# A change to a kernel

A Trainium2 kernel in raw Bass. Each change is traced through the code before it is run; then its result is given, and at the end why.

## The inputs

From the reference program:

~~~python
D_MODEL = 1024
BATCH = 1
SEQ = 256
DEPTH = 2
N_HEADS = 8
N_KV_HEADS = 2
HEAD_DIM = 64
GQA_GROUP = N_HEADS // N_KV_HEADS
ATTN_WIDTH = N_HEADS * HEAD_DIM
KV_WIDTH = N_KV_HEADS * HEAD_DIM
WINDOW = 128
BLOCK = 128
ROPE_THETA = 500000.0
ROT_DIM = HEAD_DIM // 4
POOL_SIZES = (2, 4, 8, 16)
POOL_WIDTH = D_MODEL // 2
POOL_GROUP = POOL_WIDTH // len(POOL_SIZES)
N_BRANCHES = 2
IN_WIDTH = ATTN_WIDTH + 2 * KV_WIDTH + POOL_WIDTH + N_BRANCHES * D_MODEL
D_FF = 2816
EPS = 1e-6
SSD_D_INNER = D_MODEL
SSD_HEADDIM = 64
SSD_HEADS = SSD_D_INNER // SSD_HEADDIM
SSD_GROUPS = 2
SSD_HPG = SSD_HEADS // SSD_GROUPS
SSD_STATE = 128
SSD_CONV = 4
SSD_CHUNK = 128
SSD_CONV_DIM = SSD_D_INNER + 2 * SSD_GROUPS * SSD_STATE
RET_HEADS = 4
RET_QK_DIM = 128
RET_HEAD_V = D_MODEL // RET_HEADS
RET_CHUNK = 128
ROPE_BASE = 10000.0
ATT_Q_HEADS = 16
ATT_KV_HEADS = 2
ATT_GROUP = ATT_Q_HEADS // ATT_KV_HEADS
ATT_HEAD_DIM = D_MODEL // ATT_Q_HEADS
ATT_BLOCK = 128
REL_BUCKETS = 32
def setup_inputs(seed=0):
    out = dict(first_inputs(seed))
    for name, value in second_inputs(seed + 1).items():
        if name != "x":
            out[name + "_2"] = value
    return out
def setup_inputs(seed=0):
    import zlib
    import numpy as np
    out = dict(_drawn_inputs(seed))
    spreads = {}
    factors = {'b_gate': 5.766, 'attn_sink': 8.0, 'attn_sinks_2': 6.973}
    for name, (base, spread) in spreads.items():
        noise = np.random.default_rng([zlib.crc32(name.encode()), seed]).standard_normal(out[name].shape)
        drawn = base * np.exp(spread * noise) if base else spread * noise
        out[name] = __import__('jax').numpy.asarray(drawn.astype(out[name].dtype))
    for name, factor in factors.items():
        out[name] = (out[name] * factor).astype(out[name].dtype)
    return out
~~~

## The kernel

This version passes the check below. Parts that the changes do not touch are left out, as marked.

~~~python
from contextlib import ExitStack
import numpy as np
import concourse.bass as bass
from concourse import mybir
ALU = mybir.AluOpType
ACT = mybir.ActivationFunctionType
AX = mybir.AxisListType
F32 = mybir.dt.float32
F32R = mybir.dt.float32r
ds = bass.ds
P = 128
EPS = 1e-6
SLOTS = 4
RAWS = 5
UNIT = 2048
NARROW = 256
PIECES = 8
class Table:
    def __init__(self, n, rounds):
        self.n, self.at, self.total = n, {}, [0] * n
        for uses in rounds:
            k = 0
            for name, places in uses:
                if isinstance(places, int):
                    places = [(k + i) % n for i in range(places)]
                for i, place in enumerate(places):
                    self.total[place] += 1
                    self.at[name, i] = (place, self.total[place])
                k = places[-1] + 1
    def use(self, name, i=0):
        return self.at[name, i]
MIXER_UNITS = (21, 56)
# ... lines 33 to 39 stand in the diff
SPLITS = (
    [("mixp", 2), ("turn_y", 4)],
    [("turn_r", 4), ("turn_s", 4), ("turn_y", 4)],
)
# ... lines 44 to 50 stand in the diff
KV = 272
HEADS = (0, 3, 6, 9, 12, 14, 16)
def tables(depth):
    def every(of):
        return [[((b, l, name), n) for name, n in of[b]] for b in range(2) for l in range(depth)]
    norms = []
    for b in range(2):
# ... lines 58 to 66 left out
    chunks = Table(2, every(CHUNKS))
    last = {}
# ... lines 69 to 72 left out
    return dict(
        last=last,
        work=Table(4, every(WORK)),
        split=Table(1, every(SPLITS)),
        chunks=chunks,
# ... lines 78 to 81 left out
def build(nc, a):
    depth, dm, d_ff = a["ffn1_w1"].shape
    kd = dm // P
# ... lines 85 to 102 left out
    with ExitStack() as ctx:
        def sb(name, shape, dt=F32):
            return ctx.enter_context(nc.sbuf_tensor(name, shape, dt))
        def sem(name):
            return ctx.enter_context(nc.semaphore(name))
        w_hi = sb("w_hi", [P, SLOTS, UNIT], F32R)
        raw = sb("raw", [P, RAWS, UNIT])
        w_lo = nc.alloc_sbuf_tensor_at("w_lo", [P, RAWS, UNIT], F32R, offset=nc.sbuf_base - RAWS * UNIT * 4)
# ... lines 111 to 116 stand in the diff
        ident = sb("ident", [P, P])
        field = sb("field", [P, 14400])
        vec = sb("vec", [P, 100])
        row = sb("row", [P, 64])
        bias = sb("bias", [P, 2, dm])
        final_gain = sb("final_gain", [P, kd])
        causal = sb("causal", [P, 3 * P])
        rope1 = sb("rope1", [P, 2, 2, 16])
        blk = sb("blk", [P, 5632])
        sm = sb("sm", [P, 512])
        post = sb("post", [P, dm])
        sq = sb("sq", [P, 8])
        ms = sb("ms", [P, 8])
        rs = sb("rs", [P, 2])
# ... lines 131 to 144 left out
        decay = blk[:, 0:1024].rearrange("p (h q) -> p h q", h=4)
        rope2 = blk[:, 1024:1536].rearrange("p (r s n) -> p r s n", r=2, s=2)
        rel_bias = blk[:, 1536:5632].rearrange("p (h k) -> p h k", h=16)
        work = [ctx.enter_context(nc.psum_tensor(f"work{i}", [P, 512], F32)) for i in range(4)]
        acc = [ctx.enter_context(nc.psum_tensor(f"acc{i}", [P, 512], F32)) for i in range(4)]
        def view(at, *shape):
            n = int(np.prod(shape))
            assert at + n <= 14400
            names = "abcd"[:len(shape)]
            return field[:, at:at + n].rearrange(f"p ({' '.join(names)}) -> p {' '.join(names)}",
                                                 **dict(zip(names, shape)))
        A = dict(
# ... lines 157 to 159 left out
            qT=view(7168, 8, 2 * P), e=lambda g, r, hp: view(9216 + 512 * (4 * r + hp), 2, 2 * P), pooled=view(13312, 4, 2 * P),
            rope=view(9216, 2, 2, 160),
        )
        probs_t = lambda hp: view(7168 + 512 * hp, 4, P)
        mixed2 = view(0, 2, dm)
        R = dict(qk=view(2048, 2, dm), v=view(4096, 2, dm), g=view(6144, 2, dm), qT=view(8192, 8, 2 * P),
                 w=view(10240, 4, 3 * P), rope=(view(8192, 8, P), view(9216, 8, P)))
        def places(g, r, hp):
            if g:
                at = 5120 + 512 * hp if r else 4096 + 256 * hp
            elif r:
                at = 10240 + 512 * hp if hp < 3 else 2048
# ... lines 172 to 179 stand in the diff
                 y=view(7168, 2, dm))
        heads16 = lambda at: sm[:, at:at + 32].rearrange("p (r h) -> p r h", r=2)
        dt_x, dt_e, dt_z, dt_z2, dt_q, dt, da = (heads16(96 + 32 * i) for i in range(7))
        dt_abs = heads16(480)
        factors = sm[:, 320:352]
        starts = heads16(224)
# ... lines 186 to 195 left out
        raw_loaded = [sem(f"raw_loaded{s}") for s in range(RAWS)]
        hi_split = [sem(f"hi_split{s}") for s in range(SLOTS)]
        unit_split = [sem(f"unit_split{s}") for s in range(SLOTS)]
        unit_used = [sem(f"unit_used{s}") for s in range(SLOTS)]
        work_filled = [sem(f"work_filled{i}") for i in range(4)]
        work_read = [sem(f"work_read{i}") for i in range(4)]
# ... lines 202 to 214 left out
        chunk_read = [sem(f"chunk_read{i}") for i in range(2)]
        exponents_bounded = sem("exponents_bounded")
        dve_step = sem("dve_step")
        rows_ready = sem("rows_ready")
        tops_ready = sem("tops_ready")
        probs_ready = sem("probs_ready")
# ... lines 221 to 226 stand in the diff
        out_hi = sem("out_hi")
        out_split = sem("out_split")
        gate_ready = sem("gate_ready")
        mixed_ready = sem("mixed_ready")
        table_ready = sem("table_ready")
        scratch_stored = sem("scratch_stored")
# ... lines 233 to 274 left out
        def count(kind, block, l, name, i=0):
            return T[kind].use((block, l, name), i)
        def unit_count(pos):
            return pos % SLOTS, pos // SLOTS + 1
# ... lines 279 to 282 left out
        def used_count(pos, r=1):
            slot, n = unit_count(pos)
            return slot, n * 2 + (r + 1)
# ... lines 286 to 301 left out
        def norm_count(block, l, name, r=0):
            return count("norms", block, l, name, r)[1]
        def squared_count(block, l, name, r=0):
            return count("squares", block, l, name, r)[1]
        def mean_count(block, l, name, r=0):
# ... lines 307 to 309 left out
        def chunk_count(block, l, name, i=0, r=1):
# ... lines 311 to 314 left out
        def events(block, l, per, k):
            return l * per[block] + (per[0] * depth if block else 0) + k
        PASSES, ROWS, GATES = (1, 2), (0, 2), (8, 12)
# ... lines 318 to 323 left out
        def _(sp):
            def load(pos, parts):
                at, _ = raw_count(pos)
                if pos >= RAWS:
                    slot, n = used_count(pos - RAWS)
                    sp.wait_ge(unit_used[slot], n)
                for dst, src in parts(raw[:, at, :]):
                    sp.dma_start(dst, src).then_inc(raw_loaded[at], 16)
            def rows(name, l, k0, n, c0, cols):
                w = a[name].rearrange("l (t p) n -> l p t n", p=P)
                return w[l, :, k0:k0 + n, c0:c0 + cols]
            def gate_up(block, name, l, j, k0):
                wg, wu, off, _ = w_f[block, name]
# ... lines 337 to 347 left out
            def small(block, l, name):
# ... lines 349 to 363 left out
                sp.dma_start(row[:, 0:w.shape[1]], w[ds(l, 1), :].partition_broadcast(P)).then_inc(vec_loaded, 16)
# ... lines 365 to 396 left out
            def whole(name, l, k0, c0, cols=512, kts=4):
                def parts(dst):
                    d = dst[:, 0:kts * cols].rearrange("p (t n) -> p t n", t=kts)
                    n = kts // 2
                    return tuple((d[:, i * n:(i + 1) * n, :], rows(name, l, k0 + i * n, n, c0, cols)) for i in (1, 0))
                return parts
# ... lines 403 to 417 left out
            def mixer2(l):
                m = first_unit[1, l, "m"]
                at = iter(range(m, m + 56))
                def chunks(name, c0, n, k0=0, col=lambda c: c):
                    for c in range(n):
                        for k in (0, 4):
                            load(next(at), whole(name, l, k0 + k, c0 + 512 * c))
                def branch(i, between=lambda: None):
                    w = a["w_branch_2"].rearrange("l m (t p) n -> l m p t n", p=P)
                    for c in range(2):
                        for k in (0, 4):
# ... lines 429 to 432 left out
                            load(next(at), parts)
                            between()
                            between = lambda: None
                chunks("w_in_2", 2576, 2)
                small(1, l, "m")
                for k in (0, 4):
                    def parts(dst, k=k):
                        d = dst[:, 0:4 * KV].rearrange("p (t n) -> p t n", t=4)
# ... lines 441 to 447 stand in the diff
                branch(1)
                chunks("w_in_2", 6928 + 2 * dm, 2)
                chunks("w_in_2", 1024, 3)
                def again():
                    pair, n = chunk_count(1, l, "gate_r", 1)
                    sp.wait_ge(chunk_read[pair], n)
                    sp.dma_start(bias[:, 0, :], a["b_gate_2"][ds(l, 1), 0:dm].partition_broadcast(P)) \
                        .then_inc(bias_loaded[0], 16)
                branch(2, again)
                chunks("w_in_2", 0, 2)
                chunks("w_in_2", 6928, 2)
# ... lines 459 to 496 left out
        def _(pool):
# ... lines 498 to 502 left out
            def row_scale(block, l, name, r):
                n = norm_count(block, l, name, r)
                pool.wait_ge(squared, squared_count(block, l, name, r))
                if (block, l, name) == (1, 0, "pre_f1"):
                    nc.gpsimd.tensor_scalar(ms[:, 4 + r:5 + r], ms[:, r:r + 1], EPS, sq[:, 4 + r:5 + r], ALU.mult,
                                            ALU.add).then_inc(eps_added, 1)
# ... lines 509 to 516 left out
            def inverse(block, l, g, r):
                n = events(block, l, [2 * n for n in PASSES], 2 * g + r + 1)
                pool.wait_ge(probs_ready, 4 * n)
                nc.gpsimd.tensor_tensor(total[:, r, :], total[:, r, :], sink_e[:, r, :], ALU.add).then_inc(totals_added, 1)
# ... lines 521 to 554 left out
        def _(pe):
            for s in range(SLOTS):
                pe.sem_inc(unit_used[s], 2)
# ... lines 558 to 569 left out
            def turn(block, l, name, src, pairs, wait):
                for i in pairs:
# ... lines 572 to 574 left out
                    transposes(bank, src, 2 * i * P).then_inc(work_filled[bank], 1)
            def turned(block, l, name, i):
                bank, n = count("work", block, l, name, i)
                pe.wait_ge(work_read[bank], n + 1)
            def turn_h(stage, r):
                banks = turn_banks(stage, r)
                for pair in range(4):
# ... lines 582 to 586 left out
                    for t in range(2):
                        kt = 2 * pair + t
# ... lines 589 to 591 left out
            def first_chunk(stage, pos, out, early=lambda: None):
                turn_at = 4 if not stage else 6
                for r in range(2):
                    for q in range(2):
                        slot, n = unit_count(pos + q)
                        if stage or r:
                            pe.wait_ge(unit_split[slot], n + 1)
                        for t in range(4):
                            kt = 4 * q + t
                            if not stage and r == 0 and t == 0:
                                pe.wait_ge(first_split, q + 1)
                            if not stage and r == 0 and t == 2:
                                pe.wait_ge(unit_split[slot], n + 1)
                            if r == 0 and kt == turn_at:
                                turn_h(stage, 1)
                            if kt % 2 == 0:
                                pe.wait_ge(xt_ready, turn_count(stage, r, kt // 2))
                            last = product(xt_hi, xt_lo, kt, r, pos + q, t * 512, 512, out(r), kt == 0, kt == kd - 1)
                        last.then_inc(unit_used[slot], 1)
            def ffn(block, name, l):
# ... lines 612 to 615 left out
                def gate_up_rows(pos, j, q, r):
                    slot, n = unit_count(pos + q)
                    pe.wait_ge(unit_split[slot], n + 1)
                    if q == 0:
                        pe.wait_ge(hidden_ready, hidden_before + (j * 2 + (r + 1)))
                    for t in range(4):
                        kt = 4 * q + t
                        last = product(xt_hi, xt_lo, kt, r, pos + q, t * 512, 512, work[2 + r][:, :],
                                       kt == 0, kt == kd - 1)
                    last.then_inc(unit_used[slot], 1)
# ... lines 626 to 639 left out
                def down(pos, step, r, k0=0, first=False, end=False):
                    slot, n = unit_count(pos)
                    pe.wait_ge(unit_split[slot], n + 1)
# ... lines 643 to 646 left out
                    down_part(pos, r, 1, k0, first, end).then_inc(unit_used[slot], 1)
# ... lines 648 to 681 left out
                down_part(u + 3 * steps - 1, 1, 1, 2, end=True).then_inc(unit_used[slot], 1)
            def part(block, l, name, i, q, pos, r, x, kts=4, cols=512, units=2, turn_name=None):
                pair, n = count("chunks", block, l, name, i)
                if q == 0:
                    pe.wait_ge(chunk_read[pair], n * 2 - 1 + r)
                slot, nu = unit_count(pos)
                pe.wait_ge(unit_split[slot], nu + 1)
                for t in range(kts):
                    kt = kts * q + t
                    if turn_name and r == 0 and kt % 2 == 0:
                        turned(block, l, turn_name, kt // 2)
# ... lines 693 to 698 stand in the diff
                        part(block, l, name, i, q, pos, r, x, kts, cols, len(units), turn_name)
            def project_out(block, l, pos):
                def rows(c, q, r, turn_name=None):
                    u = pos + 2 * q + c
                    slot, nu = unit_count(u)
                    pe.wait_ge(unit_split[slot], nu + 1)
                    if q == 0:
                        pair, n = T["last"][block, l][r]
                        pe.wait_ge(chunk_read[pair], n + c + 1)
                    for t in range(4):
                        kt = 4 * q + t
                        if turn_name and kt % 2 == 0:
                            turned(block, l, turn_name, kt // 2)
                        last = product(yt_hi, yt_lo, kt, r, u, t * 512, 512, acc[2 * r + c][:, :], kt == 0, kt == kd - 1)
                    last.then_inc(unit_used[slot], 1)
# ... lines 714 to 723 left out
            def fill(block, l, name, i=0):
                bank, n = count("work", block, l, name, i)
                pe.wait_ge(work_read[bank], n)
                return work[bank], work_filled[bank]
            def scores(block, l, g, r, q, k):
                cols = P * key_tiles(block, r)
# ... lines 730 to 741 left out
            def probs_turned(block, l, g, r, e):
                nk = key_tiles(block, r)
                for hp in range(4):
                    bank, filled = fill(block, l, f"probsT{g}{r}", hp)
                    pe.wait_ge(probs_scaled, events(block, l, [8 * n for n in PASSES], 8 * g + 4 * r + hp + 1))
# ... lines 747 to 751 left out
            def values(block, l, g, r, e, v, kv):
                nk = key_tiles(block, r)
                pair, n = count("chunks", block, l, f"pv{g}")
                pe.wait_ge(chunk_read[pair], n * 2)
# ... lines 756 to 773 left out
            def mixer1(l):
# ... lines 775 to 777 left out
                pair, _ = count("chunks", 0, l, "q")
                def rows(name, i, q, r):
                    part(0, l, name, i, q, m + {"gate": 5 + 2 * i, "gate_b": 11, "br_p": 13 + i, "br_a": 15 + i}[name] + q, r,
                         upper if name == "br_a" else yt if name == "br_p" else xt, units=1 if name[:2] == "br" else 2)
                def both(name, i, q):
                    for r in range(2):
                        rows(name, i, q, r)
# ... lines 785 to 788 left out
                pe.wait_ge(blk_loaded, events(0, l, (48, 48), 48))
                pair, n = chunk_count(0, l, "p")
                pe.wait_ge(chunk_read[pair], n)
# ... lines 792 to 827 left out
                pe.wait_ge(chunk_read[pair], n)
# ... lines 829 to 833 left out
            def mixer2(l):
                m = first_unit[1, l, "m"]
                xt, yt = (xt_hi, xt_lo), (yt_hi, yt_lo)
                def chunk(name, c, first, x=xt, turn_name=None, **kw):
                    project(1, l, name, c, (m + first, m + first + 1), x, turn_name=turn_name, **kw)
                def transposed(name, src, tiles, k0=0):
                    for i in range(tiles // 2):
                        bank, n = count("work", 1, l, name, k0 + i)
                        pe.wait_ge(work_read[bank], n)
                        transposes(bank, src, 2 * i * P).then_inc(work_filled[bank], 1)
                def half(name, c, q, first, r, x=xt, turn_name=None):
                    part(1, l, name, c, q, m + first + q, r, x, turn_name=turn_name)
                def both(name, c, q, first, x=xt, turn_name=None):
                    for r in range(2):
                        half(name, c, q, first, r, x, turn_name)
                pair, _ = count("chunks", 1, l, "rqk")
# ... lines 850 to 857 stand in the diff
                half("rv", 0, 0, 10, 1)
                for i in range(4):
                    bank, filled = fill(1, l, "decay", i)
                    turned(1, l, "rqkT", i // 2)
                    turned(1, l, "rqkT", 2 + i // 2)
                    nc.tensor.matmul(bank[:, 0:2 * P], R["qT"][:, 4 + i, 0:P], R["qT"][:, i, :], start=True, stop=True)
# ... lines 864 to 879 stand in the diff
                    probs_turned(1, l, g, r, B["e"])
                def gather(g, r):
                    values(1, l, g, r, B["e"], B["v"], lambda hp: g)
                attend(0, 0)
                chunk("rg", 0, 14)
                for c in range(2):
                    pair, n = chunk_count(1, l, "rv", c)
                    pe.wait_ge(chunk_read[pair], n)
                for i in range(4):
                    r, hp = divmod(i, 2)
                    bank, filled = fill(1, l, "ret", i)
# ... lines 891 to 907 left out
                turn(1, l, "turn_r", R["g"], range(4), lambda i: pe.wait_ge(ret_ready, l + 1))
# ... lines 909 to 935 left out
                def turn_xbc(pairs):
                    for i in pairs:
                        bank, n = count("work", 1, l, "xbcT", i)
                        pe.wait_ge(work_read[bank], n)
                        transposes(bank, S["rows"], 2 * i * P).then_inc(work_filled[bank], 1)
# ... lines 941 to 943 left out
                pe.wait_ge(chunk_read[pair], n)
                turn_xbc(range(4))
                pair, n = chunk_count(1, l, "pv1")
                pe.wait_ge(chunk_read[pair], n)
# ... lines 948 to 976 left out
                def weigh(hd):
                    pair, n = count("chunks", 1, l, "ys", hd // 8)
                    if hd % 8 == 0:
                        pe.wait_ge(chunk_read[pair], n * 2)
# ... lines 981 to 1015 left out
        def _(act):
# ... lines 1017 to 1041 left out
            def squares(src, k, to):
                for r in range(2):
                    last = nc.scalar.activation(to[:, r * dm:(r + 1) * dm], src[:, r, :], ACT.Square,
                                                scale=dm ** -0.5, accum_out=sq[:, k + r:k + r + 1])
# ... lines 1046 to 1049 left out
            def square_out(stage, pos, r):
                slot, n = used_count(pos, r)
                summed, m = half_count(stage, r)
                for c in range(2):
# ... lines 1054 to 1058 left out
                    nc.scalar.activation(junk[:, i * half:(i + 1) * half], acc[i][:, :], ACT.Square,
                                         scale=dm ** -0.5, accum_out=sq[:, i:i + 1]).then_inc(out_squared, 1)
# ... lines 1061 to 1075 left out
            def turn_hi_rows(stage, r, pairs):
                g = gain(stages[stage][2])
                banks = turn_banks(stage, r)
                for pair in pairs:
                    act.wait_ge(h_turned, turn_count(stage, r, pair))
                    for t in range(2):
                        kt = 2 * pair + t
# ... lines 1083 to 1085 left out
            def silu(u, j, r):
                slot, n = used_count(u + 3 * j if j else u + 1, r)
                act.wait_ge(unit_used[slot], n)
                nc.scalar.activation(act_gate[:, r, :], work[2 + r][:, 0:NARROW], ACT.Silu,
                                     scale=rs[:, r:r + 1]).then_inc(silu_ready, 1)
# ... lines 1091 to 1192 left out
            def take(block, l, name, i, pos, parts, func=ACT.Copy):
                pair, _ = count("chunks", block, l, name, i)
                for r in range(2):
                    slot, n = used_count(pos, r)
                    act.wait_ge(unit_used[slot], n)
                    for cols, dst in parts:
                        last = nc.scalar.activation(dst(r), acc[2 * pair + r][:, cols], func, scale=rs[:, r:r + 1])
                    last.then_inc(chunk_read[pair], 1)
            def copy_bank(block, l, name, i, dst):
                bank, n = count("work", block, l, name, i)
                act.wait_ge(work_filled[bank], n)
                nc.scalar.copy(dst, work[bank][:, :].rearrange("p (t n) -> p t n", t=2)).then_inc(work_read[bank], 1)
            def gate(block, l, name, i, g, k):
                pair, _ = count("chunks", block, l, name, i)
                for r in range(2):
                    act.wait_ge(chunk_read[pair], chunk_count(block, l, name, i, r)[1])
                    nc.scalar.activation(g[:, r, :], g[:, r, :], ACT.Tanh, scale=0.5).then_inc(gate_ready, 1)
            def softmax(block, l, g, r, e):
                cols = P * key_tiles(block, r)
                act.wait_ge(tops_ready, events(block, l, [2 * n for n in PASSES], 2 * g + r + 1))
                nc.scalar.activation(sink_e[:, r, :], sink_e[:, r, :], ACT.Exp)
                for i in range(4):
                    for j in range(2):
                        piece, n = e(g, r, i)[:, j, 0:cols], 4 * (i // 2) + i % 2 + 2 * j
# ... lines 1217 to 1219 left out
            def scale_probs(block, l, g, r, e):
                act.wait_ge(inv_ready, events(block, l, [2 * n for n in PASSES], 2 * g + r + 1))
                for i in range(4):
                    for j in range(2):
                        piece, n = e(g, r, i)[:, j, 0:P * key_tiles(block, r)], 4 * (i // 2) + i % 2 + 2 * j
                        last = nc.scalar.activation(piece, piece, ACT.Copy, scale=inv[:, r, n:n + 1])
                    last.then_inc(probs_scaled, 1)
            def values_high(block, l, g):
                pair, _ = count("chunks", block, l, f"pv{g}")
                for c in range(2):
                    act.wait_ge(pv_done, events(block, l, [4 * n for n in PASSES], 4 * g + 2 + c + 1))
                    nc.scalar.copy(yt_hi[:, 4 + 2 * c:6 + 2 * c, :], acc[2 * pair + c][:, :].rearrange("p (t n) -> p t n", t=2)) \
                        .then_inc(out_hi, 1)
            def copy_probs(block, l, g, r, e):
                n = 2 * P * key_tiles(block, r)
                for hp in range(4):
                    bank, m = count("work", block, l, f"probsT{g}{r}", hp)
                    act.wait_ge(work_filled[bank], m)
                    nc.scalar.copy(e(g, r, hp).rearrange("p s n -> p (s n)"), work[bank][:, 0:n]).then_inc(work_read[bank], 1)
# ... lines 1239 to 1241 left out
                def through(u):
                    while at[0] <= m + u:
                        split(at[0])
                        at[0] += 1
# ... lines 1246 to 1280 left out
            def mixer2(l):
# ... lines 1282 to 1287 left out
                def through(u):
                    ahead(m + u + 1 - at[0])
                def rows(name, c, last, dst, func=ACT.Copy):
                    take(1, l, name, c, m + last, [(slice(0, 512), lambda r: dst[:, r, c * 512:(c + 1) * 512])], func)
                ahead(1)
                act.wait_ge(rs_ready, norm_count(1, l, "pre_m", 1))
                rows("rqk", 0, 1, R["qk"])
                through(5)
                rows("rqk", 1, 3, R["qk"])
                through(6)
# ... lines 1298 to 1315 stand in the diff
                softmax(1, l, 0, 0, B["e"])
                act.wait_ge(dt_abs_ready, l + 1)
                nc.scalar.activation(dt_e[:, :, :], dt_abs[:, :, :], ACT.Exp, scale=-1.0)
                nc.scalar.activation(a_exp, row[:, 16:32], ACT.Exp).then_inc(dt_exp_ready, 1)
                through(17)
                scale_probs(1, l, 0, 0, B["e"])
                rows("rg", 0, 15, R["g"], ACT.Silu)
                through(19)
                rows("rg", 1, 17, R["g"], ACT.Silu)
                copy_probs(1, l, 0, 0, B["e"])
                through(21)
                softmax(1, l, 0, 1, B["e"])
# ... lines 1328 to 1336 left out
                for c in range(2):
                    act.wait_ge(pv_done, events(1, l, [4 * n for n in PASSES], 2 + c + 1))
                    nc.scalar.copy(B["oT"][:, 2 * c:2 * c + 2, :], acc[2 * pair + c][:, :].rearrange("p (t n) -> p t n", t=2)) \
                        .then_inc(chunk_read[pair], 1)
# ... lines 1341 to 1350 left out
                act.wait_ge(unit_used[slot], n)
                pair, n = chunk_count(1, l, "pv0")
                act.wait_ge(chunk_read[pair], n)
                nc.scalar.copy(yt_hi[:, 0:4, :], B["oT"]).then_inc(out_hi, 1)
# ... lines 1355 to 1367 left out
                def take_xbc(i):
                    bank, n = count("work", 1, l, "xbcT", i)
                    act.wait_ge(work_filled[bank], n)
# ... lines 1371 to 1373 left out
                    nc.scalar.copy(S["padded"][:, 2 * i:2 * i + 2, 3:2 * P + 3],
                                   work[bank][:, :].rearrange("p (t n) -> p t n", t=2)).then_inc(work_read[bank], 1)
# ... lines 1376 to 1388 left out
                act.wait_ge(unit_used[slot], n)
# ... lines 1390 to 1410 left out
                def decays(i):
# ... lines 1412 to 1414 left out
                    nc.scalar.activation(x, x, ACT.Relu, scale=-1.0).then_inc(exponents_bounded, 1)
# ... lines 1416 to 1419 left out
                    nc.scalar.activation(w, x, ACT.Exp, scale=-1.0).then_inc(decay_ready, 1)
                bank, n = count("work", 1, l, "acs")
                act.wait_ge(work_read[bank], n + 1)
# ... lines 1423 to 1451 left out
        def _(dve):
# ... lines 1453 to 1459 left out
            def split(pos):
# ... lines 1461 to 1464 left out
                at, _ = raw_count(pos)
# ... lines 1466 to 1473 left out
            def turn_lo(block, l, name, pairs, hi, lo, k0, scale):
                for i in pairs:
                    bank, _ = count("work", block, l, name, i)
# ... lines 1477 to 1484 left out
            def turn_lo_rows(stage, r, pairs):
                g = gain(stages[stage][2])
                banks = turn_banks(stage, r)
                for pair in pairs:
                    dve.wait_ge(xt_hi_ready, turn_count(stage, r, pair))
                    for t in range(2):
                        kt, k = 2 * pair + t, slice(r * P, (r + 1) * P)
# ... lines 1492 to 1502 left out
            def add(stage, pos, r, by, signal):
# ... lines 1504 to 1543 left out
            def enter(stage, end=None, by=0.5):
# ... lines 1545 to 1566 left out
                elif end == "final":
                    dve.wait_ge(final_loaded, 16)
                    nc.vector.tensor_tensor(vec[:, 0:kd], vec[:, 0:kd], final_gain[:, :], ALU.mult).then_inc(gain_scaled, 1)
# ... lines 1570 to 1590 left out
            def ffn(block, name, l):
# ... lines 1592 to 1617 left out
                for j in range(steps - 2):
                    hidden_halves(j)
                    split(u + 5 + 3 * j)
                    if j == 2 and stage == 0:
                        dve.wait_ge(table_ready, 1)
                        nc.vector.tensor_tensor(field[0:16, 5000:5384], work[1][0:16, 0:3 * P], field[0:16, 4600:4984],
                                                ALU.add).then_inc(table_ready, 1)
# ... lines 1625 to 1652 left out
            def add_bias(block, l, name, i, pos, g, slot_, c, rows=range(2)):
                pair, _ = count("chunks", block, l, name, i)
                for r in rows:
                    slot, n = used_count(pos, r)
                    dve.wait_ge(unit_used[slot], n)
                    nc.vector.scalar_tensor_tensor(g[:, r, :], acc[2 * pair + r][:, :], rs[:, r:r + 1],
                                                   bias[:, slot_, c * half:(c + 1) * half], ALU.mult, ALU.add) \
                        .then_inc(chunk_read[pair], 1)
            def place_k(kk, k):
                for r in range(2):
# ... lines 1663 to 1676 stand in the diff
                settle()
                mark(nc.vector.tensor_tensor(top[:, r, :], top[:, r, :], sink, ALU.max))
                settle()
                mark(nc.vector.tensor_scalar(minus_top[:, r, :], top[:, r, :], -1.0, None, ALU.mult))
                settle()
                nc.vector.tensor_tensor(sink_e[:, r, :], sink, top[:, r, :], ALU.subtract).then_inc(tops_ready, 1)
            def values_low(block, l, g):
                pair, _ = count("chunks", block, l, f"pv{g}")
                for c in range(2):
                    dve.wait_ge(out_hi, events(block, l, (2, 3), (block + c + 1)))
                    nc.vector.tensor_tensor(yt_lo[:, 4 + 2 * c:6 + 2 * c, :],
                                            acc[2 * pair + c][:, :].rearrange("p (t n) -> p t n", t=2),
                                            yt_hi[:, 4 + 2 * c:6 + 2 * c, :].bitcast(F32), ALU.subtract) \
                        .then_inc(chunk_read[pair], 1)
            def gated(block, l, name, c, pos, g, k, rows=range(2)):
                pair, _ = count("chunks", block, l, name, c)
                dve.wait_ge(gate_ready, events(block, l, GATES, k))
                for r in rows:
                    slot, n = used_count(pos, r)
                    dve.wait_ge(unit_used[slot], n)
                    gg = g[:, r, c * half:(c + 1) * half]
                    nc.vector.scalar_tensor_tensor(gg, gg, 1.0, acc[2 * pair + r][:, :], ALU.add, ALU.mult) \
                        .then_inc(chunk_read[pair], 1)
            def mixer1(l):
                m = first_unit[0, l, "m"]
                dve.sem_clear(dve_step)
                done[0] = 0
                at = [m + 4]
                def through(u):
                    while at[0] <= m + u:
                        split(at[0])
# ... lines 1708 to 1714 stand in the diff
                            x = A["qk"][32 * i:32 * i + 32, :, 0:512].rearrange("p r (t n) -> p t r n", t=4)
                            y = A["qT"][32 * o:32 * o + 32, 0:4, :].rearrange("p t (r n) -> p t r n", r=2)
                            nc.vector.transpose(y[:, :, :, 32 * i:32 * i + 32], x[:, :, :, 32 * o:32 * o + 32])
                def turn_k():
                    for o in range(4):
                        c = 32 * (o % 2)
                        for i in range(4):
                            x = A["qk"][32 * i:32 * i + 32, :, 512:640].rearrange("p r (g n) -> p g r n", g=2)
                            y = A["qT"][32 * o:32 * o + 32, 4:6, :].rearrange("p g (r n) -> p g r n", r=2)
                            last = nc.vector.transpose(y[:, :, :, 32 * i:32 * i + 32], x[:, :, :, c:c + 32])
                    last.then_inc(qk_turned, 1)
                def turn_probs(outs):
                    dve.wait_ge(probs_scaled, events(0, l, [8 * n for n in PASSES], 4))
# ... lines 1728 to 1736 left out
                dve.wait_ge(chunk_read[pair], n)
# ... lines 1738 to 1753 left out
                dve.wait_ge(bias_loaded[0], events(0, l, (16, 32), 16))
# ... lines 1755 to 1758 left out
                dve.wait_ge(blk_loaded, events(0, l, (48, 48), 48))
# ... lines 1760 to 1764 left out
                dve.wait_ge(bias_loaded[1], events(0, l, (16, 16), 16))
# ... lines 1766 to 1779 left out
                for c in range(2):
                    for r in range(2):
                        gated(0, l, "br_a", c, m + 15 + c, A["gate"][0], 2 * c + 2, (r,))
                        pair, n = chunk_count(0, l, "br_a", c, r)
                        dve.wait_ge(chunk_read[pair], n)
                        g = [A["gate"][i][:, r, c * half:(c + 1) * half] for i in range(2)]
                        nc.vector.tensor_tensor(g[0], g[0], g[1], ALU.add).then_inc(mixed_ready, 1)
# ... lines 1787 to 1791 left out
            def mixer2(l):
# ... lines 1793 to 1800 left out
                def through(u):
                    ahead(m + u + 1 - at[0])
                tt, stt, ts = nc.vector.tensor_tensor, nc.vector.scalar_tensor_tensor, nc.vector.tensor_scalar
# ... lines 1804 to 1806 left out
                dve.wait_ge(chunk_read[pair], n)
                pair, n = chunk_count(1, l, "rqk", 0)
                dve.wait_ge(chunk_read[pair], n)
                for r in range(2):
# ... lines 1811 to 1814 left out
                    mark(tt(b_[:, :, 0:64], x[:, :, 64:P], wide(1, 0, 64), ALU.mult))
                    mark(tt(b_[:, :, 64:P], x[:, :, 0:64], wide(1, 64, P), ALU.mult))
                    settle()
                    last = tt(x, a_, b_, ALU.add)
                    if not r:
                        mark(last)
                        settle()
                        through(8)
                last.then_inc(rows_ready, 1)
                through(9)
                pair, n = chunk_count(1, l, "akv")
                dve.wait_ge(chunk_read[pair], n)
# ... lines 1827 to 1836 stand in the diff
                    dve.wait_ge(work_filled[bank], n)
                    tt(R["w"][:, i, 0:2 * P], work[bank][:, 0:2 * P], decay[:, i, :], ALU.mult)
                    tt(R["w"][:, i, 2 * P:3 * P], work[bank][:, 2 * P:3 * P], decay[:, i, 0:P], ALU.mult) \
                        .then_inc(work_read[bank], 1)
# ... lines 1841 to 1847 stand in the diff
                    bank, n = count("work", 1, l, "ret", i)
                    dve.wait_ge(work_filled[bank], n)
                    for s in range(2):
                        mark(nc.vector.bn_stats(bn[:, 2 * i + s, :], work[bank][:, s * 256:(s + 1) * 256]))
                settle()
                for i in range(8):
                    mark(nc.vector.bn_aggr(mv[:, i, :], bn[:, i, :]))
                settle()
                ts(ret_var, mv[:, :, 1], EPS, None, ALU.add).then_inc(ret_var_ready, 1)
                for i in range(4):
                    r, hp = divmod(i, 2)
                    bank, n = count("work", 1, l, "ret", i)
# ... lines 1860 to 1863 left out
                    last.then_inc(work_read[bank], 1)
                through(19)
                for c in range(2):
                    pair, n = chunk_count(1, l, "rg", c)
                    dve.wait_ge(chunk_read[pair], n)
                dve.wait_ge(ret_rstd_ready, l + 1)
                for i in range(4):
                    bank, n = count("work", 1, l, "ret", i)
                    dve.wait_ge(work_read[bank], n + 1)
# ... lines 1873 to 1881 left out
                dve.wait_ge(bias_loaded[0], events(1, l, (16, 32), 16))
# ... lines 1883 to 1896 left out
                dve.wait_ge(bias_loaded[1], events(1, l, (16, 16), 16))
                add_bias(1, l, "gate_a0", 0, m + 27, B["gate"][:, :, 0:512], 1, 0)
                through(30)
                dve.wait_ge(out_hi, events(1, l, (2, 3), 1))
                tt(yt_lo[:, 0:4, :], B["oT"], yt_hi[:, 0:4, :].bitcast(F32), ALU.subtract).then_inc(out_split, 1)
# ... lines 1902 to 1930 left out
                dve.wait_ge(work_filled[bank], n)
# ... lines 1932 to 1935 left out
                nc.vector.tensor_copy(factors, work[bank][:, 0:32]).then_inc(work_read[bank], 1)
                dve.wait_ge(work_read[bank], n + 1)
                through(40)
                x, y = S["padded"], S["conv"]
                def convolve(g):
                    for i in (2 * g, 2 * g + 1):
                        bank, n = count("work", 1, l, "xbcT", i)
                        dve.wait_ge(work_read[bank], n + 1)
# ... lines 1944 to 1952 left out
                def mix_a(c):
                    for name in ("br_r", "br_a"):
                        pair, n = chunk_count(1, l, name, c)
                        dve.wait_ge(chunk_read[pair], n)
# ... lines 1957 to 1969 left out
                def rows_xs(c):
                    for r in range(2):
# ... lines 1972 to 1975 left out
                        by = lambda v: v.unsqueeze(2).broadcast_to([P, 8, 64])
# ... lines 1977 to 1994 left out
                by_head = lambda k, n: factors[:, k:k + n].unsqueeze(2).broadcast_to([P, n, 64])
# ... lines 1996 to 2010 left out
                def skipped(g):
                    pair, _ = count("chunks", 1, l, "ys", g)
# ... lines 2013 to 2065 left out
                for c in range(2):
                    pair, _ = count("chunks", 1, l, "br_s", c)
# ... lines 2068 to 2088 left out
def constants():
    f = np.float32
    rows = np.arange(2 * P)
    ang = lambda base, n: rows[:, None].astype(f) * (1.0 / (f(base) ** (np.arange(0, n, 2, dtype=f) / f(n))))[None, :]
    def rope(base, n):
        c, s = np.cos(ang(base, n)).astype(f), np.sin(ang(base, n)).astype(f)
        both = np.stack([np.concatenate([c, c], 1), np.concatenate([-s, s], 1)], 1)
        return np.ascontiguousarray(both.reshape(2, P, 2, n).transpose(1, 0, 2, 3), dtype=f)
# ... lines 2097 to 2104 left out
    decay = np.stack([np.where(diff >= 0, np.exp(np.maximum(diff, 0) * np.log(1.0 - 2.0 ** (-5.0 - i))), 0.0)
# ... lines 2106 to 2153 left out
~~~

## The check

Each version is built for the chip and then run in the instruction-level simulator with its race detector on. The run must end, and the outputs must be finite and agree with the reference within bounds. A version can fail by a data race, a semaphore race, a deadlock, NaN or inf, wrong values, a read of memory that it has not written, or a refusal by the build. The simulator fills memory that was never written with NaN and refuses most reads of bytes that still belong to an earlier tile.

## Change 1, to the kernel above

~~~diff
--- before.py
+++ after.py
@@ -33,7 +33,7 @@
 WORK = (
     [("pool", 2), ("mixp", 2), ("scores00", 4), ("scores01", 4), ("probsT01", 4),
      ("turn_y", 4)],
-    [("rqkT", 4), ("decay", 4), ("qkT", 5), ("scores00", 4), ("ret", 4), ("probsT00", 4), ("scores01", 4), ("turn_r", 4),
+    [("rqkT", 4), ("decay", 4), ("kT", 1), ("scores00", 4), ("ret", 4), ("probsT00", 4), ("scores01", 4), ("turn_r", 4),
      ("probsT01", 4), ("scores10", 4), ("scores11", 4), ("probsT10", 4), ("probsT11", 4),
      ("acs", 1), ("xbcT", 6), ("xsT", 4), ("cb", 2), ("mid", 2), ("turn_s", 4), ("turn_y", 4)],
 )
@@ -44,7 +44,7 @@
 CHUNKS = (
     [("q", (0,)), ("kv", (1,)), ("p", (0,)), ("gate", (1, 0, 1)), ("pv0", (0,)), ("gate_b", (1,)), ("br_p", (1, 1)),
      ("br_a", (0, 1))],
-    [("rqk", (0, 1)), ("akv", (0,)), ("aq", (1, 0)), ("rv", (1, 0)), ("rg", (1, 0)), ("gate_r", (1, 0)), ("pv0", (1,)),
+    [("rqk", (0, 1)), ("akv", (0,)), ("aq", (1, 0, 1, 0)), ("rv", (1, 0)), ("rg", (1, 0)), ("gate_r", (1, 0)), ("pv0", (1,)),
      ("br_r", (0, 1)), ("gate_a0", (0,)), ("pv1", (1,)), ("gate_a1", (0,)), ("xbc", (1, 0, 1)), ("br_a", (0, 1)),
      ("z", (0, 1)), ("gate_s", (0, 0)), ("ys", (1, 1)), ("br_s", (1, 0))],
 )
@@ -111,6 +111,7 @@
         h = sb("h", [P, 2, dm])
         xt_hi = sb("xt_hi", [P, kd, 2 * P], F32R)
         xt_lo = sb("xt_lo", [P, kd, 2 * P], F32R)
+        xt_both = nc.alloc_sbuf_tensor_at("xt_both", [P, 2, kd, 2 * P], F32R, offset=nc.sbuf_base - 2 * kd * 2 * P * 4)
         yt_hi = sb("yt_hi", [P, kd, 2 * P], F32R)
         yt_lo = sb("yt_lo", [P, kd, 2 * P], F32R)
         after = nc.alloc_sbuf_tensor_at("after", [P, 16, 2, P], F32, offset=nc.sbuf_base - 2 * kd * 2 * P * 4)
@@ -172,8 +173,8 @@
             else:
                 at = (512, 768, 1536, 1792)[hp]
             return view(at, 2, 2 * P if r else P)
-        B = dict(q=view(11776, 2, dm), oT=view(11776, 4, 2 * P), k=view(13824, 2, P), v=view(14080, 2, P),
-                 kk=view(2048, 2, 2, P), kT=view(3072, 2, 2 * P), qT=view(8192, 8, 2 * P), gate=view(9728, 2, dm), e=places)
+        B = dict(oT=view(11776, 4, 2 * P), k=view(13824, 2, P), v=view(14080, 2, P),
+                 kk=view(2048, 2, 2, P), kT=view(3072, 2, 2 * P), qT=view(11776, 8, 2 * P), gate=view(9728, 2, dm), e=places)
         S = dict(rows=view(2048, 2, 1536), padded=view(5120, 12, 2 * P + 3), z=view(2048, 2, dm), cb=view(4096, 2, 3 * P),
                  conv=lambda t: view(11776 + 256 * t if t < 10 else 9216 + 256 * (t - 10), 2 * P),
                  skip=view(7168, 2, dm), xdt=view(5120, 2, dm), gate=view(9728, 2, dm), seg=view(11776, 6, 2 * P), scaled=view(13312, dm),
@@ -221,6 +222,7 @@
         totals_added = sem("totals_added")
         inv_ready = sem("inv_ready")
         probs_scaled = sem("probs_scaled")
+        low_taken = sem("low_taken")
         qk_turned = sem("qk_turned")
         probs_turned_low = sem("probs_turned_low")
         pv_done = sem("pv_done")
@@ -441,7 +443,8 @@
                         return ((d[:, :, 0:256], rows("w_in_2", l, k, 4, 6672, 256)),
                                 (d[:, :, 256:KV], rows("w_in_2", l, k, 4, 2560, 16)))
                     load(next(at), parts)
-                chunks("w_in_2", 5648, 2)
+                for c in range(4):
+                    load(next(at), whole("w_in_2", l, 0, 5648 + 256 * c, 256, 8))
                 chunks("w_in_2", 3600, 2)
                 chunks("w_in_2", 4624, 2)
                 chunks("w_in_2", 6928 + dm, 2)
@@ -693,6 +696,20 @@
                     last = product(x[0], x[1], kt, r, pos, t * cols, cols, acc[2 * pair + r][:, 0:cols],
                                    kt == 0, q == units - 1 and t == kts - 1)
                 last.then_inc(unit_used[slot], 1)
+            def project_turned(block, l, name, i, pos):
+                pair, n = count("chunks", block, l, name, i)
+                slot, nu = unit_count(pos)
+                pe.wait_ge(unit_split[slot], nu + 1)
+                for j in range(2):
+                    pe.wait_ge(chunk_read[pair], n * 2 - 1 + j)
+                    tiles = [slice(kt * 256 + j * P, kt * 256 + (j + 1) * P) for kt in range(kd)]
+                    for kt in range(kd):
+                        nc.tensor.matmul(acc[2 * pair + j][:, :], w_hi[:, slot, tiles[kt]], xt_both[:, :, kt, :],
+                                         start=kt == 0, stop=False)
+                    for kt in range(kd):
+                        last = nc.tensor.matmul(acc[2 * pair + j][:, 0:2 * P], w_lo[:, pos % RAWS, tiles[kt]],
+                                                xt_hi[:, kt, :], start=False, stop=kt == kd - 1)
+                    last.then_inc(unit_used[slot], 1)
             def project(block, l, name, i, units, x, kts=4, cols=512, turn_name=None):
                 for q, pos in enumerate(units):
                     for r in range(2):
@@ -850,8 +867,8 @@
                 first_chunk(number[1, l, "m"], m, lambda r: acc[2 * pair + r][:, :])
                 chunk("rqk", 1, 2)
                 chunk("akv", 0, 4, cols=KV)
-                chunk("aq", 0, 6)
-                chunk("aq", 1, 8)
+                for c in range(4):
+                    project_turned(1, l, "aq", c, m + 6 + c)
                 pe.wait_ge(rows_ready, events(1, l, ROWS, 1))
                 transposed("rqkT", R["qk"], 8)
                 half("rv", 0, 0, 10, 0)
@@ -864,16 +881,14 @@
                     nc.tensor.matmul(bank[:, 2 * P:3 * P], R["qT"][:, 4 + i, P:2 * P], R["qT"][:, i, P:2 * P],
                                      start=True, stop=True).then_inc(filled, 1)
                 both("rv", 0, 1, 10)
-                for c in range(2):
+                both("rv", 1, 0, 12)
+                pe.wait_ge(rows_ready, events(1, l, ROWS, 2))
+                transposed("kT", B["kk"].rearrange("p r g n -> p r (g n)"), 2)
+                both("rv", 1, 1, 12)
+                for c in (2, 3):
                     pair, n = chunk_count(1, l, "aq", c)
                     pe.wait_ge(chunk_read[pair], n)
-                transposed("qkT", B["q"], 8)
-                both("rv", 1, 0, 12)
-                pe.wait_ge(rows_ready, events(1, l, ROWS, 2))
-                transposed("qkT", B["kk"].rearrange("p r g n -> p r (g n)"), 2, 4)
-                both("rv", 1, 1, 12)
-                for i in range(5):
-                    turned(1, l, "qkT", i)
+                turned(1, l, "kT", 0)
                 def attend(g, r):
                     scores(1, l, g, r, lambda hp: B["qT"][:, 4 * g + hp, :], lambda hp: B["kT"][:, g, :])
                 def turn_probs(g, r):
@@ -1298,18 +1313,28 @@
                 take(1, l, "akv", 0, m + 5, [(slice(0, P), lambda r: B["k"][:, r, :]),
                                              (slice(P, 2 * P), lambda r: B["v"][:, r, :]),
                                              (slice(2 * P, KV), lambda r: dt_x[:, r, :])])
-                through(8)
-                rows("aq", 0, 7, B["q"])
+                def low_halves(c):
+                    pair, _ = count("chunks", 1, l, "aq", c)
+                    for j in range(2):
+                        slot, n = used_count(m + 6 + c, j)
+                        act.wait_ge(unit_used[slot], n)
+                        nc.scalar.copy(B["qT"][:, 2 * c + j, :], acc[2 * pair + j][:, 2 * P:4 * P]).then_inc(low_taken, 1)
+                through(9)
+                low_halves(0)
                 through(10)
-                rows("aq", 1, 9, B["q"])
+                low_halves(1)
+                through(11)
+                low_halves(2)
                 for i in range(4):
                     copy_bank(1, l, "rqkT", i, R["qT"][:, 2 * i:2 * i + 2, :])
+                low_halves(3)
                 through(13)
                 rows("rv", 0, 11, R["v"])
-                for i in range(4):
-                    copy_bank(1, l, "qkT", i, B["qT"][:, 2 * i:2 * i + 2, :])
                 through(14)
-                copy_bank(1, l, "qkT", 4, B["kT"])
+                bank, n = count("work", 1, l, "kT")
+                act.wait_ge(work_filled[bank], n)
+                nc.scalar.activation(B["kT"], work[bank][:, :].rearrange("p (t n) -> p t n", t=2), ACT.Copy,
+                                     scale=64 ** -0.5).then_inc(work_read[bank], 1)
                 through(15)
                 rows("rv", 1, 13, R["v"])
                 through(16)
@@ -1663,14 +1688,14 @@
                     last = nc.vector.tensor_copy(kk[:, r, :, :].rearrange("p g (s d) -> p g s d", s=2),
                                                  k(r).rearrange("p (g d) -> p g d", g=2).unsqueeze(2).broadcast_to([P, 2, 2, 64]))
                 return last
-            def mask_scores(block, l, g, r, e, by_head, sink):
+            def mask_scores(block, l, g, r, e, by_head, sink, by):
                 cols = P * key_tiles(block, r)
                 for hp in range(4):
                     bank, n = count("work", block, l, f"scores{g}{r}", hp)
                     dve.wait_ge(work_filled[bank], n)
                     piece = e(g, r, hp)[:, :, 0:cols]
                     nc.vector.scalar_tensor_tensor(
-                        piece, work[bank][:, :].rearrange("p (s n) -> p s n", s=2)[:, :, 0:cols], 64 ** -0.5,
+                        piece, work[bank][:, :].rearrange("p (s n) -> p s n", s=2)[:, :, 0:cols], by,
                         by_head(r, slice(4 * (hp // 2) + hp % 2, 4 * (hp // 2) + hp % 2 + 3, 2)), ALU.mult, ALU.add).then_inc(work_read[bank], 1)
                     dve.wait_ge(work_read[bank], n + 1)
                     mark(nc.vector.tensor_reduce(top[:, r, 4 * (hp // 2) + hp % 2:4 * (hp // 2) + hp % 2 + 3:2], piece, AX.X, ALU.max))
@@ -1708,7 +1733,7 @@
                         at[0] += 1
                 def mask(r):
                     mask_scores(0, l, 0, r, A["e"], lambda r, hp: band[:, r, :].unsqueeze(1).broadcast_to([P, 2, 256]),
-                                row[:, 0:8])
+                                row[:, 0:8], 64 ** -0.5)
                 def turn_q():
                     for o in range(4):
                         for i in range(4):
@@ -1827,10 +1852,21 @@
                 mark(tt(dt_x, dt_x, row[:, 0:16].unsqueeze(1).broadcast_to([P, 2, 16]), ALU.add))
                 settle()
                 stt(dt_abs, dt_x, -1.0, dt_x, ALU.mult, ALU.max).then_inc(dt_abs_ready, 1)
+                def halves_added(c):
+                    pair, _ = count("chunks", 1, l, "aq", c)
+                    for j in range(2):
+                        dve.wait_ge(low_taken, 8 * l + 2 * c + j + 1)
+                        tt(B["qT"][:, 2 * c + j, :], acc[2 * pair + j][:, 0:2 * P], B["qT"][:, 2 * c + j, :], ALU.add) \
+                            .then_inc(chunk_read[pair], 1)
+                halves_added(0)
+                through(10)
+                halves_added(1)
                 through(11)
+                halves_added(2)
                 bank, n = count("work", 1, l, "rqkT", 3)
                 dve.wait_ge(work_filled[bank], n)
                 place_k(B["kk"], lambda r: B["k"][:, r, :]).then_inc(rows_ready, 1)
+                halves_added(3)
                 through(12)
                 for i in range(4):
                     bank, n = count("work", 1, l, "decay", i)
@@ -1841,7 +1877,7 @@
                 through(15)
                 def mask(g, r):
                     mask_scores(1, l, g, r, B["e"], lambda r, hs: rel_bias[:, 8 * g:8 * g + 8, (0 if r else P):2 * P][:, hs, :],
-                                row[:, 48 + 8 * g:56 + 8 * g])
+                                row[:, 48 + 8 * g:56 + 8 * g], rs[:, r:r + 1])
                 mask(0, 0)
                 through(17)
                 for i in range(4):
~~~

### Trace

1. The hunks, in order.
 - WORK: `("qkT", 5)` becomes `("kT", 1)`, in the work banks.
 - CHUNKS: `aq` goes from (1, 0) to (1, 0, 1, 0), in the acc pairs.
 - `xt_both` is a new F32R name over `xt_hi` and `xt_lo`.
 - `B`: `q` is dropped; `qT` moves from 8192 to 11776.
 - `low_taken` is a new semaphore.
 - SP: the `aq` units become four loads of 8 k-tiles by 256 columns.
 - PE: `project_turned` is new; the `aq` calls use it, and the waits and transposes after `rv` are rearranged.
 - ACT: `low_halves` is new, and the `kT` copy gains a scale.
 - DVE: `mask_scores` takes `by`, which is `64 ** -0.5` in mixer1 and `rs[:, r:r + 1]` in mixer2; `halves_added` is new.

2. Work ring. rqkT uses banks 0-3 and decay uses 0-3. The old qkT took 0, 1, 2, 3, 0; kT now takes bank 0. Both leave the next start at bank 1 for scores00. `transposed("kT", ..., 2)` runs once with i=0, k0=0, and `turned(1, l, "kT", 0)` asks for the same entry. The counts agree.

3. Chunk ring. rqk takes pairs 0, 1; akv 0; aq 1, 0, 1, 0; rv 1, 0. `project_turned` waits `n * 2 - 1 + j`, the same form as `part`. Each aq use is released by two DVE increments, j=0 and j=1, so the two per use are kept.

4. Can increments from ACT and DVE on `chunk_read` meet one wait out of order? For aq1 on pair 0, DVE waits for `low_taken`, which ACT raises after its akv `take` in its own queue; the Trainium skill's PSUM page calls the ScalarE and VectorE queues strict FIFO. So the akv increments come first. For rv0 on pair 1, ACT waits for unit m+11 used, whose product PE issues after `half("rv", 0, 0, 10, 1)`, which waited `2n`, both DVE reads of aq2. rv1 repeats this on pair 0: both rows of q=0 wait before q=1. Ordered in each case.

5. Units. Old: two chunks of two units, m+6 to m+9. New: four units at the same positions. `whole(..., 256, 8)` fills 8*256 = 2048 columns by two DMAs, as before, so `raw_loaded` moves by the same amount. `project_turned` increments `unit_used[slot]` once per j, matching `used_count(m + 6 + c, j)`. The bodies of the splits are left out; the unit is still full width.

6. The product. `tiles[kt]` is `kt*256 + j*128`, within 2048 (last end 7*256+256 = 2048). `w_hi` [128,128] is stationary; `xt_both[:, :, kt, :]` is [128, 2, 256], 512 moving columns, one bank. The kt=0 start overwrites all 512. Columns 0:256 get hi*hi, 256:512 get w_hi*x_lo; the second loop adds w_lo*x_hi to 0:256. The sum of the halves is the three-term product. The stop flag covers only 0:256; the PSUM page says the last flag does nothing observable on hardware, so columns 256:512 are complete too there.

7. Who writes `xt_both`? Its offset is `sbuf_base - 2*8*256*4` = 16384 bytes back, exactly `xt_hi` and then `xt_lo` (8192 each), as [2, kd, 256]. Both are filled as F32R before `first_chunk` ends, with `xt_ready` waited on by PE. The bytes are written, under the other two names, and already in the matmul's dtype.

8. PSUM sharing. ACT reads columns 256:512 of acc[2*pair+j]; DVE reads 0:256 of the same bank. Is that a collision? DVE waits `low_taken >= 8*l + 2*c + j + 1`. For l=0: c=0 gives 1, 2; c=3 gives 7, 8. At l=1 c=0 j=0 it is 9. ACT alone increments, 8 per layer, so its read is complete first. PE's next write waits for DVE's increment. Closed.

9. Deadlock, by hand. ACT `through(9)` needs m+5 used; akv depends only on rqk0 having been read. PE aq0 needs rqk1 read, by ACT earlier. DVE `halves_added(0)` follows low_taken 1, 2. `through(10)` needs m+6 used on both engines, and PE reaches it. aq2 needs halves 0; aq3 needs halves 1; neither depends on anything later. ACT copies rqkT before `low_halves(3)`; PE transposes rqkT after aq3 without needing aq3 read. DVE reaches rqkT 3 after halves 2, places k, then halves 3. PE unit m+12 needs ACT `through(13)` and DVE `through(12)`, both after halves 3, which needs m+9 used and the rqkT transposes. No cycle appears.

10. Readiness of qT and kT. Before `attend(0, 0)`, PE waits aq2 on pair 1 and aq3 on pair 0; those totals contain aq0 and aq1. The in-place add in `halves_added` runs element for element. kT is closed by `turned`.

11. Layout. qT spans 11776 to 13824. `e(0,1)` ends at 10240+3*512 = 11776; `R["w"]` ends there too; k starts at 13824. `oT` spans 11776 to 12800 and covers qT tiles 0-3: is it written too early? ACT writes it after `pv_done`, and the g=0 scores precede those products on PE, whose matmuls complete in program order. The g=1 tiles 4-7 begin at 12800, just past oT. S conv, seg and scaled overlap, but xbcT follows probsT11 in the ring. The destination of gate_r lies in left-out lines; a full [2, 1024] gate would not fit beside oT in 12800 to 13824. The first write at 11776 now waits m+6 instead of m+7, still in mixer2.

12. Arithmetic. Formerly `take` scaled q rows by rs and the mask by 1/8. Now the kT copy carries 1/8, and `by = rs[:, r:r + 1]` scales each score row. Query tokens of row block r lie on the score partitions, so the pointer is the right one; k and v still carry rs from `take`. mixer1 passes 1/8 itself. rs reaches DVE through ACT's `rs_ready` wait and low_taken, and later takes in mixer2 use the same rs. One PSUM input and SBUF pointer are legal on VectorE.

13. Weighing. No printed line yields a fault. The riskiest new access is DVE's read of the bank that ACT also reads, closed by `dve.wait_ge(low_taken, ...)`; next is qT under oT, closed by the `pv_done` wait. What remains is left-out text: the split bodies, other uses of 11776 to 13824, and the builder's view of `xt_both`. The forecast is a pass.

Verdict before the run: it passes the check (chance of passing: 79 in 100).

### Result

The version read memory that it had not written, or went out of bounds.

~~~text
RuntimeError: Attempt to read data for sbuf tensor xt_both_50 (id: 12) accessed memory that's potentially conflicting with
  - xt_hi (line 105, 
~~~

## Trying a fix

The message refuses a read through `xt_both` (printed `xt_both_50`, id 12) because its memory conflicts with `xt_hi`; the text is cut after that name, so whether `xt_lo` follows is not shown. The change's `alloc_sbuf_tensor_at("xt_both", ...)` starts 2*8*256*4 = 16384 bytes back, over both 8192-byte tensors. They are written under their own names, and `project_turned` reads them under a third that nothing writes. The simulator's ownership follows the name, not only the bytes, so step 7's argument does not help. The repair must give writers and readers one tensor while retaining the 512-column moving operand. Allocating `xt_both` and making `xt_hi` and `xt_lo` its slices does that at unchanged addresses; splitting the matmul would lose the merged product. The change adds no other printed overlay.

~~~diff
--- before.py
+++ after.py
@@ -110,7 +110,6 @@
         w_lo = nc.alloc_sbuf_tensor_at("w_lo", [P, RAWS, UNIT], F32R, offset=nc.sbuf_base - RAWS * UNIT * 4)
         h = sb("h", [P, 2, dm])
-        xt_hi = sb("xt_hi", [P, kd, 2 * P], F32R)
-        xt_lo = sb("xt_lo", [P, kd, 2 * P], F32R)
-        xt_both = nc.alloc_sbuf_tensor_at("xt_both", [P, 2, kd, 2 * P], F32R, offset=nc.sbuf_base - 2 * kd * 2 * P * 4)
+        xt_both = sb("xt_both", [P, 2, kd, 2 * P], F32R)
+        xt_hi, xt_lo = xt_both[:, 0, :, :], xt_both[:, 1, :, :]
         yt_hi = sb("yt_hi", [P, kd, 2 * P], F32R)
         yt_lo = sb("yt_lo", [P, kd, 2 * P], F32R)
~~~

All accesses to the halves now belong to one allocated tensor, so the ownership conflict should disappear. Space, dtype, addresses and semaphore counts are unchanged. The slices are access patterns, and the printed uses only index them; a left-out line could still need a tensor handle. The refusal may also have hidden a later fault, such as the stop flag that covers only columns 0:256, or an overlap of qT's new place with a left-out use. These risks are moderate, and a pass is more likely. Chance of passing: 77 in 100.

The patched version passed the check.

The run confirms that slices of one allocation satisfy the check; it was not run on a chip. The patch only quiets the check: the bytes, matmuls and waits are as before, and nothing is given up. "that nothing writes" guesses at left-out lines: no printed line does. "the printed uses only index them" is false: `product(xt_hi, xt_lo, kt, r, pos + q, ...)` passes them whole. The run also bears out the partial stop flag, in the simulator.

## Why change 1 failed

The deciding rule comes from the check's text and the message: the simulator refuses most reads of bytes that still belong to another tensor, although the address is right and the data is there. Before the change, the printed products took `xt_hi` and `xt_lo` themselves. The lines that write the two are left out; that reader and writer shared an owner there is inferred from the message and from the pass of the version before the change.

The objection is the checker's only. A chip would read the intended values here; not run on a chip.

The trace in hindsight. Step 7 went wrong. It asked the right question, "Who writes `xt_both`?", and found the deciding fact: "The bytes are written, under the other two names". It then closed on the address and the F32R dtype, assuming that the simulator follows bytes alone.

The check printed above says that the simulator "refuses most reads of bytes that still belong to an earlier tile". An overlay that is read but never written in the printed code was enough to doubt that closing before the run. Step 13 came near with "the builder's view of `xt_both`" but listed it as a remainder instead of ranking it first. Its "No printed line yields a fault" was false: the allocation of `xt_both` and its read in `project_turned` are printed.

The sum in step 7 is right. The recounts in steps 3, 5 and 8 also hold. The patched version keeps those lines, so the run bears out that they satisfy the simulator; it does not settle a chip.

To carry over. When a change reads existing bytes through a new overlaid allocation, check that something writes them under that allocation before the read; a matching address and dtype do not satisfy a simulator that tracks the owning tensor. Slices of one allocation share an owner.
